# A change to a kernel

A Trainium2 kernel in Tile for eight cores. Each change is traced through the code before it is run; then its result is given, and at the end why.

## The inputs

From the reference program:

~~~python
D_MODEL = 1024
BATCH = 1
SEQ = 256
DEPTH = 2
GRID_W = 64
CTX_LEN = 256
D_MIX = D_MODEL
NA_HEADS = 8
NA_HEAD_DIM = 64
NA_WIDTH = NA_HEADS * NA_HEAD_DIM
NA_KR = 8
NA_KC = 16
DN_HEAD_DIM = 128
DN_WIDTH = D_MIX - NA_WIDTH
DN_HEADS = DN_WIDTH // DN_HEAD_DIM
DN_CONV = 5
DN_CHUNK = 64
ROPE_THETA = 10000.0
D_FF_DENSE = 2816
N_EXPERTS = 8
TOP_K = 2
D_FF_EXPERT = 3584
N_DENSE = (DEPTH + 1) // 2
N_MOE = DEPTH // 2
DEEPNORM_ALPHA = (2.0 * DEPTH) ** 0.25
DEEPNORM_BETA = (8.0 * DEPTH) ** -0.25
P_IN = 3 * NA_WIDTH + 4 * DN_WIDTH + 4 * DN_HEADS
LN_EPS = 1e-5
RMS_EPS = 1e-6
kernel_name = 'hybrid_natten_gdn_moe_diffusion_block'
_drawn_inputs = setup_float32
def setup_float32(seed: int = 0) -> dict:
    key = jax.random.key(0)
    ks = jax.random.split(key, 32)
    f32 = jnp.float32
    D = D_MODEL
    def nrm(k, shape, s):
        return jax.random.normal(k, shape, f32) * s
    dt = jnp.exp(jax.random.uniform(ks[9], (DEPTH, 2, DN_HEADS), f32, math.log(1e-3), math.log(1e-1)))
    return {
        'x': nrm(ks[0], (BATCH, SEQ, D), 1.0),
        'c': nrm(ks[1], (BATCH, D), 1.0),
        'ctx': nrm(ks[2], (BATCH, CTX_LEN, D), 1.0),
        'c_ctx': nrm(ks[3], (D,), 1.0),
        'w_mod': nrm(ks[4], (DEPTH, D, 6 * D), 0.5 * D ** -0.5),
        'b_mod': nrm(ks[5], (DEPTH, 6 * D), 0.02),
        'w_in': nrm(ks[6], (DEPTH, D, P_IN), D ** -0.5),
        'dn_conv_w': nrm(ks[7], (DEPTH, DN_CONV, 3 * DN_WIDTH), DN_CONV ** -0.5),
        'dn_a_log': jnp.log(jax.random.uniform(ks[8], (DEPTH, 2, DN_HEADS), f32, 1.0, 16.0)),
        'dn_dt_bias': dt + jnp.log(-jnp.expm1(-dt)),
        'dn_norm_g': 1.0 + nrm(ks[10], (DEPTH, DN_HEAD_DIM), 0.02),
        'na_rpb': nrm(ks[11], (DEPTH, NA_HEADS, 2 * NA_KR - 1, 2 * NA_KC - 1), 0.1),
        'na_out_g': 1.0 + nrm(ks[12], (DEPTH, NA_WIDTH), 0.02),
        'w_out': nrm(ks[13], (DEPTH, D_MIX, D), DEEPNORM_BETA * D_MIX ** -0.5),
        'ln1_g': 1.0 + nrm(ks[14], (DEPTH, D), 0.02),
        'ln1_b': nrm(ks[15], (DEPTH, D), 0.02),
        'ln2_g': 1.0 + nrm(ks[16], (DEPTH, D), 0.02),
        'ln2_b': nrm(ks[17], (DEPTH, D), 0.02),
        'ffn_w_gate': nrm(ks[18], (N_DENSE, D, D_FF_DENSE), D ** -0.5),
        'ffn_w_up': nrm(ks[19], (N_DENSE, D, D_FF_DENSE), D ** -0.5),
        'ffn_w_down': nrm(ks[20], (N_DENSE, D_FF_DENSE, D), DEEPNORM_BETA * D_FF_DENSE ** -0.5),
        'moe_router': nrm(ks[21], (N_MOE, D, N_EXPERTS), D ** -0.5),
        'moe_w_gate': nrm(ks[22], (N_MOE, N_EXPERTS, D, D_FF_EXPERT), D ** -0.5),
        'moe_w_up': nrm(ks[23], (N_MOE, N_EXPERTS, D, D_FF_EXPERT), D ** -0.5),
        'moe_w_down': nrm(ks[24], (N_MOE, N_EXPERTS, D_FF_EXPERT, D), DEEPNORM_BETA * D_FF_EXPERT ** -0.5),
    }
def setup_float32(seed=0):
    import zlib
    import numpy as np
    out = dict(_drawn_inputs(seed))
    spreads = {}
    factors = {'b_mod': 3.564, 'dn_a_log': 4.161, 'dn_norm_g': 44.786, 'na_rpb': 8.0, 'na_out_g': 26.511}
    for name, (base, spread) in spreads.items():
        noise = np.random.default_rng([zlib.crc32(name.encode()), seed]).standard_normal(out[name].shape)
        drawn = base * np.exp(spread * noise) if base else spread * noise
        out[name] = __import__('jax').numpy.asarray(drawn.astype(out[name].dtype))
    for name, factor in factors.items():
        out[name] = (out[name] * factor).astype(out[name].dtype)
    return out
def setup_inputs():
    return {k: jnp.asarray(v).astype(jnp.bfloat16) for k, v in setup_float32(0).items()}
~~~

## The kernel

This version passes the check below. Parts that the changes do not touch are left out, as marked.

~~~python
import math
from contextlib import ExitStack
import ml_dtypes
import numpy as np
import concourse.bass as bass
import concourse.tile as tile
from concourse import mybir
BF = mybir.dt.bfloat16
F32 = mybir.dt.float32
AF = mybir.ActivationFunctionType
OP = mybir.AluOpType
AX = mybir.AxisListType
RG = [list(range(8))]
C8 = ("core_a", "core_b", "hbm")
ALPHA = 4.0 ** 0.25
# ... lines 16 to 27 left out
def _consts():
    i = np.arange(128)
    ident = np.eye(128)
# ... lines 31 to 42 left out
    iota = np.tile(np.arange(256)[None, :], (128, 1))
    cb = np.concatenate([ident, ones, flip, mrev, low, iota], 1).astype(ml_dtypes.bfloat16)
# ... lines 45 to 72 left out
def _body(nc, tc, ins, outs, es):
    pid = nc.partition_id()
    d = pid % 2
    h = pid // 2
    V, S, G, T = nc.vector, nc.scalar, nc.gpsimd, nc.tensor
    dma = nc.sync.dma_start
# ... lines 79 to 83 left out
    cp = es.enter_context(tc.sbuf_pool(name="cp", bufs=1))
    mm = es.enter_context(tc.sbuf_pool(name="mm", bufs=1))
    pp = es.enter_context(tc.psum_pool(name="pp", bufs=8))
    KB8 = 8192
    WB = 13 * KB8
    def M(name, shape, dt, off):
        return mm.tile(shape, dt, name=name, tag=name, offset=off)
    class Arena:
        def __init__(self, base, end):
            self.cur, self.end = base, end
        def tile(self, shape, dt, name=None, tag=None):
            n = int(np.prod(shape[1:])) * (2 if dt == BF else 4)
            off = self.cur
            self.cur += (n + 31) // 32 * 32
            assert self.cur <= self.end, (name, self.cur, self.end)
            return M(name, shape, dt, off)
    NOSYNC = mybir.DependencyInfo(mybir.DependencyClass.NoSync, mybir.DependencyReason.DATA)
    def after(inst, *on):
        for o in on:
            tc.add_manual_dep(inst.ins, o.ins.name, NOSYNC, reason="order on the engine")
        return inst
    EXPLN, EXPTANH, SILU = "natural_log_exp_and_others", "exp_and_others", "silu_and_others"
# ... lines 106 to 108 left out
    def gate(inst, on):
        if on is not None:
            tc.add_manual_dep(inst.ins, on.ins.name, SYNC, reason="order of loads")
        return inst
    def ps(shape, dt=F32, tag="a", bufs=4):
        return pp.tile(shape, dt, name="ps" + tag, tag=tag, bufs=bufs)
    def pn(shape, dt=F32):
        return ps(shape, dt, "n", 2)
    def warm(rhs, n):
        p = ps([128, 512], F32, "n", 2)
        for _ in range(n):
            T.matmul(p[:, 0:rhs.shape[1]], ident, rhs, start=True, stop=True)
    def pz_(shape, dt=F32):
        return ps(shape, dt, "b", 2)
    def xchg(out, in_, **pat):
        xchgs([out[:]], [(out[:], in_[:])], **pat)
# ... lines 125 to 131 left out
    def xchg2(pairs, **pat):
        with tc.collective(replica_groups=RG, shared_outs=[o for o, _ in pairs], sems=len(pairs)) as cc:
            incs = [cc.remote_dma_broadcast_einops(o, i, remote_sem=r, **pat) for r, (o, i) in zip(cc.sems, pairs)]
            for r, (o, _), n in zip(cc.sems, pairs, incs):
                cc.wait_inc(r, n, acquire=[o])
    wmp = [None, None]
    cv = cp.tile([128, 2, 8], BF, name="cv")
    dma(out=cv[:, 0, :], in_=ins["c_ctx"][:].rearrange("(k p) -> p k", p=128))
    dma(out=cv[:, 1, :], in_=ins["c"][0].rearrange("(k p) -> p k", p=128))
    cb = cp.tile([128, 1024], BF, name="cb")
# ... lines 142 to 144 left out
    ident = cb[:, 0:128]
# ... lines 146 to 148 left out
    low, iota = cb[:, 640:768], cb[:, 768:1024]
    m16T, m16N, moff = cd[:, 1024:1152], cd[:, 1152:1280], cd[:, 1280:1408]
    incl = cf[:, 0:128]
    identf, onesf, iota8 = cg[:, 0:128], cg[:, 128:256], cg[:, 256:264]
# ... lines 153 to 157 left out
    e6, e5, e46, one = (ct[:, k:k + 1] for k in range(4))
# ... lines 159 to 164 left out
    def load_wmod(l, half, on=None):
        wl = wmB if half else wmA
        src = ins["w_mod"][l].rearrange("(k p) f -> p k f", p=128)
        wl[l] = M(f"wm{'AB'[half]}{l}", [128, 8, 512 if half else 256], BF, half * 4096)
        gate(dma(out=wl[l][:], in_=src[:, :, bass.ds(2048 + pid * 512, 512) if half else bass.ds(pid * 256, 256)]), on)
    bm = cp.tile([128, 2, 6], BF, name="bm")
    def load_bmod(half):
        for l in range(2):
            src = ins["b_mod"][l, bass.ds(2048 + pid * 512, 512) if half else bass.ds(pid * 256, 256)]
            dma(out=bm[:, l, 2:6] if half else bm[:, l, 0:2], in_=src.rearrange("(m p) -> p m", p=128))
    load_wmod(0, 0)
    load_bmod(0)
    dma(out=cb[:, 0:128], in_=cb_d[:, 0:128])
    modA = [cp.tile([128, 8, 4], F32, name=f"modA{l}") for l in range(2)]
    modB = [cp.tile([128, 8, 8], F32, name=f"modB{l}") for l in range(2)]
    scv = cp.tile([128, 8, 2], BF, name="scv")
    th0 = cp.tile([128, 2, 8], F32, name="th0")
    th_ = S.activation(th0[:], cv[:], AF.Tanh, scale=0.5)
    t60 = actset(EXPLN, th_)
    V.scalar_tensor_tensor(scv[:].rearrange("p k v -> p v k"), th0[:], 1.0, cv[:], OP.add, OP.mult)
    msnd = {}
    def mod_mm(l, half):
        n, wl, o = (4, wmB, 2) if half else (2, wmA, 0)
        p = pz_([128, n, 2])
# ... lines 189 to 191 left out
        snd = cp.tile([128, 2 * n], F32, name=f"msnd{l}{half}")
        msnd[l, half] = snd
        return V.scalar_tensor_tensor(snd[:].rearrange("p (m v) -> p m v", v=2), p[:], 0.5,
                                      bm[:, l, o:o + n].unsqueeze(2).to_broadcast([128, n, 2]), OP.mult, OP.add)
    def mod_x(l, half):
        xchg((modB if half else modA)[l], msnd[l, half], repeat="R p c -> S p R c")
    def mv(l, j):
        t, o = (modA[l], j) if j < 2 else (modB[l], j - 2)
        return t[:].rearrange("p r (m v) -> p (r m) v", v=2)[:, 8 * o:8 * o + 8, :]
    xar = Arena(WB + 50 * 1024, WB + 63 * 1024)
    xn_ = xar.tile([128, 4, 1024], BF, name="xnat")
    dma(out=xn_[:, 0:2, :], in_=ins["ctx"][0].rearrange("(t p) f -> p t f", p=128))
    xo_ = xar.tile([64, 1024], BF, name="xonat")
    def load_small_w(l, eng, on=None):
        w = {}
        ld = lambda **kw: gate(eng.dma_start(**kw), on)
        w["cv"] = cp.tile([128, 3, 5], BF, name=f"wcv{l}")
        cvs = ins["dn_conv_w"][l].rearrange("j c -> c j")
        for g in (1, 0, 2):
            ld(out=w["cv"][:, g, :], in_=cvs[bass.ds(512 * g + h * 128, 128), :], allow_slow_non_contiguous=True)
        w["da"] = cp.tile([128, 2], BF, name=f"wda{l}")
        for q, nm in enumerate(("dn_dt_bias", "dn_a_log")):
            s_ = ins[nm][l].rearrange("a b -> (a b)")[bass.ds(d * 4 + h, 1)]
            ld(out=w["da"][:, q:q + 1], in_=bass.AP(tensor=s_.tensor, offset=s_.offset, ap=[[0, 128], [1, 1]]))
        w["rp"] = cp.tile([128, 2, 256], BF, name=f"wrp{l}")
        rt = ins["na_rpb"]
        for qt in range(2):
            for rr in range(2):
                r = 2 * qt + rr
                off = l * 465 + (7 - r) * 31 + 15 - 63
                ld(out=w["rp"][rr * 64:(rr + 1) * 64, qt, :].rearrange("p (a b) -> p a b", a=4),
                   in_=bass.AP(tensor=rt[0].tensor, offset=off, ap=[[1, 64], [31, 4], [1, 64]]))
        return w
    def load_in_w(l, w, soff, on=None, first=False):
        ld = lambda **kw: gate(dma(**kw), on)
        src = ins["w_in"][l].rearrange("(k p) f -> p k f", p=128)
        w["dn"] = M(f"wdn{l}", [128, 8, 384], BF, soff)
        w["vba"] = cp.tile([128, 8, 80], BF, name="wvba", tag="wvba")
        w["qk"] = M(f"wqk{l}", [128, 8, 128], BF, soff + 6144)
        def dn(g):
            ld(out=w["dn"][:, :, g * 128:(g + 1) * 128], in_=src[:, :, bass.ds(1536 + 512 * g + h * 128, 128)])
        dn(1)
        ld(out=w["vba"][:, :, 64:80], in_=src[:, :, 3584:3600])
        ld(out=w["vba"][:, :, 0:64], in_=src[:, :, bass.ds(1024 + pid * 64, 64)])
        if first:
            ld(out=cf[:], in_=cf_d[bass.ds(d * 128, 128), :])
        dn(0)
        dn(2)
        if first:
            ld(out=cd[:], in_=cd_d[bass.ds(d * 128, 128), :])
            ld(out=cg[:], in_=cg_d[:])
            ld(out=xo_[0:32, :], in_=ins["ctx"][0][bass.ds(pid * 32, 32), :])
            ld(out=xo_[32:64, :], in_=ins["x"][0][bass.ds(pid * 32, 32), :])
            ld(out=cb[:, 128:], in_=cb_d[:, 128:])
        ld(out=w["qk"][:, :, 0:64], in_=src[:, :, bass.ds(pid * 64, 64)])
        ld(out=w["qk"][:, :, 64:128], in_=src[:, :, bass.ds(512 + pid * 64, 64)])
    def load_out_w(l, w, zoff, ooff, on=None):
        ld = lambda **kw: gate(dma(**kw), on)
        src = ins["w_in"][l].rearrange("(k p) f -> p k f", p=128)
        w["z"] = M(f"wz{l}", [128, 8, 512], BF, zoff)
        ld(out=w["z"][:], in_=src[:, :, 3072:3584])
        w["o"] = M(f"wo{l}", [128, 8, 1024], BF, ooff)
        for q in range(2):
            ld(out=w["o"][:, 4 * q:4 * q + 4, :],
               in_=ins["w_out"][l][512 * q:512 * q + 512, :].rearrange("(r p) f -> p r f", p=128))
    w0 = load_small_w(0, G)
    w1 = {}
    dma(out=xn_[:, 2:4, :], in_=ins["x"][0].rearrange("(t p) f -> p t f", p=128))
    msnd0 = mod_mm(0, 0)
    mod_x(0, 0)
    load_in_w(0, w0, 4 * KB8, msnd0, True)
    vec = {}
    for nm in ("ln1_g", "ln1_b", "ln2_g", "ln2_b"):
        vec[nm] = cp.tile([128, 2, 8], BF, name="v" + nm)
    vec["dng"] = cp.tile([128, 2], BF, name="vdng")
    vec["nag"] = cp.tile([128, 2, 4], BF, name="vnag")
    dngf = cp.tile([128, 2], F32, name="dngf")
    rtr = cp.tile([128, 8, 8], BF, name="rtr")
    fw = {}
    def load_later(on):
        ld = lambda **kw: gate(dma(**kw), on)
        ld(out=vec["dng"][:], in_=ins["dn_norm_g"][:, :].rearrange("l p -> p l"), allow_slow_non_contiguous=True)
        load_wmod(0, 1, on)
        load_bmod(1)
        load_out_w(0, w0, 5 * KB8, 6 * KB8, on)
        for nm in ("ln1_g", "ln1_b", "ln2_g", "ln2_b"):
            for l in range(2):
                ld(out=vec[nm][:, l, :], in_=ins[nm][l].rearrange("(k p) -> p k", p=128), allow_slow_non_contiguous=True)
        for l in range(2):
            ld(out=vec["nag"][:, l, :], in_=ins["na_out_g"][l].rearrange("(r p) -> p r", p=128), allow_slow_non_contiguous=True)
        ld(out=rtr[:], in_=ins["moe_router"][0].rearrange("(k p) e -> p k e", p=128))
        for q, nm in enumerate(("gate", "up")):
            fw[nm] = M("f" + nm, [128, 8, 352], BF, (8 + q) * KB8)
            ld(out=fw[nm][:], in_=ins["ffn_w_" + nm][0].rearrange("(k p) f -> p k f", p=128))
# ... lines 286 to 291 stand in the diff
        E = V
        i_ = E.tensor_copy(wcf[:], w["cv"][:].rearrange("p g j -> p (g j)"))
        if on is not None:
            gate(i_, on)
        dg = M(f"dg{l}", [128, 15, 128], BF, WB + 74 * 1024)
        for q in range(15):
            E.tensor_scalar(dg[:, q, :], ident, wcf[:, q:q + 1], None, OP.mult)
        dgs.append(dg)
    def make_rp(w):
        G.tensor_tensor(w["rp"][:], w["rp"][:], mrev.unsqueeze(1).to_broadcast([128, 2, 256]), OP.add)
    ET_ = mybir.EngineType
    pe_order = lambda: tc.manual_schedule(engines={ET_.PE})
    es1 = ExitStack()
    es1.enter_context(pe_order())
    pxs = [ps([128, 2, 512], BF) for k2 in range(4)]
    for t in range(4):
        for k in range(8):
            T.transpose(pxs[k // 2][:, k % 2, t * 128:(t + 1) * 128], xn_[:, t, k * 128:(k + 1) * 128], ident)
    warm(xn_[:, 0, 0:512], 4)
    sc1p = cp.tile([128, 8, 2], F32, name="sc1p")
    g0 = V.tensor_scalar(sc1p[:], mv(0, 1), 1.0, None, OP.add)
    load_later(g0)
    hT = M("hT0", [128, 8, 512], BF, 3 * KB8)
    for k in range(8):
        for v in range(2):
            src = pxs[k // 2][:, k % 2, v * 256:(v + 1) * 256]
            dst = hT[:, k, v * 256:(v + 1) * 256]
            if v or k % 4 == 3:
                hev = V.tensor_scalar(dst, src, sc1p[:, k, v:v + 1], mv(0, 0)[:, k, v:v + 1], OP.mult, OP.add)
            else:
                S.activation(dst, src, AF.Identity, scale=sc1p[:, k, v:v + 1], bias=mv(0, 0)[:, k, v:v + 1])
    xoT = cp.tile([128, 8, 64], F32, name="xoT")
    hown = cp.tile([128, 8, 64], BF, name="hown")
    tmpo = xar.tile([128, 8, 64], F32, name="tmpo")
    def b32(ap):
        return ap.unsqueeze(3).to_broadcast([128, 8, 2, 32])
    def v4(t):
        return t[:].rearrange("p k (v t) -> p k v t", v=2)
    def own_tokens():
        p = pn([128, 8, 64], BF)
        for k in range(8):
            T.transpose(p[:, k, :], xo_[:, k * 128:(k + 1) * 128], cb[0:64, 0:64])
        V.tensor_copy(xoT[:], p[:])
        G.tensor_tensor(v4(tmpo), v4(xoT), b32(sc1p[:]), OP.mult)
        G.tensor_tensor(v4(hown), v4(tmpo), b32(mv(0, 0)), OP.add)
    dbg = DEBUG or {}
    def dump(name, ap):
        if name in dbg:
            shp = list(ap.shape)
            t = nc.dram_tensor("dbg_" + name, shp, ap.dtype, kind="ExternalOutput")
            nc.sync.dma_start(out=t[tuple(slice(None) for _ in shp)], in_=ap)
    dump("hT", hT[:])
    def mixer(l, w, rhs_all, rhs_lat, lhs_tile, h_own, hook, tset, xres, extra):
        nW = 64 if l == 0 else 32
        early = Arena(WB, WB + 13 * 1024)
        pool = Arena(WB + 13 * 1024, WB + 74 * 1024)
        late = Arena(WB, WB + 13 * 1024)
        nd = lambda nm, shape, dt=BF: pool.tile(shape, dt, name=f"{nm}_{l}")
        ne = lambda nm, shape, dt=BF: early.tile(shape, dt, name=f"{nm}_{l}")
        nl = lambda nm, shape, dt=BF: late.tile(shape, dt, name=f"{nm}_{l}")
        two = lambda nm, shape, dt: [nd(nm + "a", shape, dt), nd(nm + "b", shape, dt)]
# ... lines 353 to 359 left out
        bc = lambda m: m.unsqueeze(1).to_broadcast([128, 4, 128])
# ... lines 361 to 366 left out
        def proj(g):
            p = ps([128, 512])
# ... lines 369 to 376 left out
            for v in (1, 0):
                e_ = (V.tensor_copy if v else S.copy)(pad[:, g, v, 2:258], p[:, v * 256:(v + 1) * 256])
                ev = e_ if v else ev
            return ev if g == 1 else e_
        pe_ = proj(1)
        pv = pz_([128, 4, 80])
# ... lines 383 to 387 left out
        e_ = proj(2)
        bg = nd("bg", [128, 2, 2, 2], F32)
        ba5 = ba[:].rearrange("p (v c) w e -> p v c w e", v=2)
        for c in range(2):
            V.tensor_copy(bg[:, :, c, :].unsqueeze(2).unsqueeze(4),
                          ba5[:, :, bass.ds(d * (1 - 2 * c) + c, 1), :, bass.ds(d * 4 + h, 1)])
        bgf = bg[:].rearrange("p v c w -> p (v c) w")
        daf = nd("daf", [128, 2], F32)
        after(V.tensor_copy(daf[:], w["da"][:]), pe_)
        nea = nd("nea", [128, 1], F32)
        after(S.activation(nea[:], daf[:, 1:2], AF.Exp), tset)
        xg = nd("xg", [128, 4], F32)
        V.tensor_scalar(xg[:], bgf[:, :, 1], daf[:, 0:1], None, OP.add)
# ... lines 401 to 403 left out
        after(S.activation(ex[:], ex[:], AF.Exp, scale=-1.0), tset)
        lnx = nd("lnx", [128, 2, 4], F32)
        ln_ = after(S.activation(lnx[:], ex[:], AF.Ln, bias=one), tset)
        beta = nd("beta", [128, 4], F32)
        S.activation(beta[:], lnx[:, 0, :], AF.Exp, scale=-1.0)
# ... lines 409 to 435 left out
        for v in (1, 0):
            uf = us[v][:].rearrange("p s g c -> p (s g c)")
            for c in range(2):
# ... lines 439 to 443 left out
                pf = p[:].rearrange("p g c -> p (g c)")
                th.append(after(S.activation(thts[c][:], pf, AF.Tanh, scale=0.5), t0))
                V.scalar_tensor_tensor(uf[:, bass.ds(c * 384 + d * (384 * (1 - 2 * c)), 384)], thts[c][:], 1.0, pf, OP.add, OP.mult)
            if v == 0:
                t6 = actset(EXPLN, *th)
# ... lines 449 to 540 left out
        def ptr(jn):
            v, qt = jobs[jn]
            nk, pb = (4 if v else 2), pbs[jn % 2]
            pt = pn([128, 4, 128], BF)
# ... lines 545 to 673 left out
        xchg(nar, nas, rearrange="R p S f -> S p R f")
# ... lines 675 to 737 left out
        xchg(dnr, dns, rearrange="R p S f -> S p R f")
        def wout(half, rhs):
            py = [ps([128, 4, nW]) for _ in range(2)] if half else [ps([128, 8, nW])]
# ... lines 741 to 768 left out
        py = wout(1, dnn)
        late2.mark, late2.t6, late2.dl, late2.na = late.mark, late.t6, late.dl, late.na
# ... lines 771 to 773 left out
    def resid_ln(l, nW, xres, py, gate, tset, pool, u, A, B, out, fused=False, lo=False):
        nv = nW // 32
        zd = BF if lo else F32
        zs = pool.tile([128, 8, 2, nW], BF, name="zs" + u)
        z0 = pool.tile([128, 8, nW], F32, name="z" + u)
        r4 = lambda a: a.rearrange("p k (v t) -> p k v t", v=nv)
        z = zs[:, :, 0, :] if lo else z0[:]
        p = ps([128, 2, nW])
        k1 = 0
        for y in py:
            n, k0 = y.shape[1], k1
            k1 += n
            ks = slice(k0, k1)
            V.tensor_tensor(r4(z0[:, ks]), r4(y), gate[:, ks].unsqueeze(3).to_broadcast([128, n, nv, 32]), OP.mult)
            if fused:
                V.tensor_tensor(z[:, ks], xres[:, ks], z0[:, ks], OP.add)
            else:
                V.scalar_tensor_tensor(z[:, ks], xres[:, ks], ALPHA, z0[:, ks], OP.mult, OP.add)
            if not lo:
                V.tensor_copy(zs[:, ks, 0, :], z[:, ks])
            S.activation(zs[:, ks, 1, :], z[:, ks], AF.Square)
            for k in range(k0, k1):
                T.matmul(p[:], onesn[1024][:], zs[:, k, :, :], start=(k == 0), stop=(k == 7))
        mu = pool.tile([128, nW], zd, name="mu" + u)
        rs = pool.tile([128, nW], zd, name="rs" + u)
        st = pool.tile([128, 2, nW], F32, name="st" + u)
        S.activation(st[:, 0, :], p[:, 0, :], AF.Square)
        V.tensor_copy(mu[:], p[:, 0, :])
        V.tensor_tensor(st[:, 1, :], p[:, 1, :], st[:, 0, :], OP.subtract)
        V.tensor_scalar(st[:, 1, :], st[:, 1, :], 0.0, None, OP.max)
        after(S.activation(st[:, 1, :], st[:, 1, :], AF.Ln, bias=e5), tset)
        pool.last = S.activation(rs[:], st[:, 1, :], AF.Exp, scale=-0.5)
        u1 = pool.tile([128, 8, nW], zd, name="u1" + u)
        u2 = pool.tile([128, 8, nW], zd, name="u2" + u)
        V.tensor_tensor(u1[:], z, bw(mu[:], nW), OP.subtract)
        V.tensor_tensor(u2[:], u1[:], A, OP.mult)
        u3 = pool.tile([128, 8, nW], zd, name="u3" + u)
        V.tensor_tensor(u3[:], u2[:], bw(rs[:], nW), OP.mult)
        h_ = V.tensor_tensor(out[:], u3[:], B, OP.add)
        return u1, bw(rs[:], nW), h_
    def expand(src, nW, dt, nm):
        t = cp.tile([128, 8, nW], dt, name=nm, tag="e" + nm[-1])
        nv = nW // 32
        V.tensor_copy(t[:].rearrange("p k (v t) -> p k v t", v=nv), src.unsqueeze(3).to_broadcast([128, 8, nv, 32]))
        return t[:]
    def coefs(lm, jsh, jsc, gname, bname, lv, pool, nm):
        a = pool.tile([128, 8, 2], F32, name=nm + "a")
        b = pool.tile([128, 8, 2], F32, name=nm + "b")
        s1 = pool.tile([128, 8, 2], F32, name=nm + "s")
        V.tensor_scalar(s1[:], mv(lm, jsc), 1.0, None, OP.add)
        gv = vec[gname][:, lv, :].unsqueeze(2).to_broadcast([128, 8, 2])
        bv = vec[bname][:, lv, :].unsqueeze(2).to_broadcast([128, 8, 2])
        V.tensor_tensor(a[:], s1[:], gv, OP.mult)
        V.tensor_tensor(s1[:], s1[:], bv, OP.mult)
        V.tensor_tensor(b[:], s1[:], mv(lm, jsh), OP.add)
        if lv:
            return expand(a[:, :, 1:2], 32, F32, nm + "A"), expand(b[:, :, 1:2], 32, F32, nm + "B")
        return expand(a[:], 64, BF, nm + "A"), expand(b[:], 64, BF, nm + "B")
    def affine_x(out, z, l, pre, nW, pool, E=None):
# ... lines 833 to 835 left out
        i_ = E.tensor_tensor(out[:], z[0][:], vec[pre + "_g"][:, l, :].unsqueeze(2).to_broadcast([128, 8, nW]), OP.mult)
        after(i_, z[2])
        E.tensor_tensor(t[:], out[:], z[1], OP.mult)
        return E.tensor_tensor(out[:], t[:], vec[pre + "_b"][:, l, :].unsqueeze(2).to_broadcast([128, 8, nW]), OP.add)
    def hook0(e_):
        load_wmod(1, 0, e_)
        load_wmod(1, 1, e_)
        w1.update(load_small_w(1, nc.sync, e_))
# ... lines 844 to 846 left out
    py, xa, late = mixer(0, w0, lambda k: hT[:, k, :], None, lambda k, ti: hT[:, k, ti * 128:(ti + 1) * 128],
                         lambda k: hown[:, k, :], hook0, t60, xoT[:], extra)
    load_in_w(1, w1, 2 * KB8, late.mark)
    ca = cp
    h2 = cp.tile([128, 8, 64], BF, name="h2", tag="th")
    A1, B1 = coefs(0, 3, 4, "ln1_g", "ln1_b", 0, ca, "cA")
    z = resid_ln(0, 64, xa[:], [p[:] for p in py], mv(0, 2), late.t6, late, "m0", A1, B1, h2, fused=True, lo=True)
    far = Arena(WB + 24 * 1024, WB + 58 * 1024)
    hg = M("hg", [128, 8, 8, 64], BF, WB)
    hgv = lambda t, v: t[:].rearrange("p r k (v t) -> p r k v t", v=2)[:, :, :, v] if len(t.shape) == 4 else t[:].rearrange("p k (v t) -> p k v t", v=2)[:, :, v]
    xchg2([(hgv(hg, v), hgv(h2, v)) for v in range(2)], repeat="R p k f -> S p R k f")
    x1 = cp.tile([128, 8, 64], F32, name="x1", tag="tx")
    x1_ = affine_x(x1, z, 0, "ln1", 64, late)
    dump("x1", x1[:])
    warm(h2[:].rearrange("p k t -> p (k t)"), 5)
    t_ = actset(SILU, late.last)
    act = far.tile([128, 3, 512], BF, name="act")
    tfs = [far.tile([128, 512], F32, name=f"tf{q}") for q in range(2)]
    for f in range(3):
        n = 128 if f < 2 else 96
        pg = ps([128, 512]); pu = ps([128, 512])
        if f == 0:
            for v in range(2):
                for k in range(8):
                    T.matmul(pg[0:n, :].rearrange("p (r v t) -> p r v t", v=2, t=32)[:, :, v], fw["gate"][:, k, 0:128], hgv(hg, v)[:, :, k],
                             start=(k == 0), stop=(k == 7))
        else:
            for k in range(8):
                T.matmul(pg[0:n, :], fw["gate"][:, k, f * 128:f * 128 + n], hg[:, :, k, :], start=(k == 0), stop=(k == 7))
# ... lines 876 to 878 left out
        sil = after(S.activation(tf[0:n, :], pg[0:n, :], AF.Silu), t_)
        V.tensor_tensor(act[0:n, f, :], tf[0:n, :], pu[0:n, :], OP.mult)
        if f == 0:
# ... lines 882 to 884 left out
            xchgs([modA[1][:], modB[1][:]], [(modA[1][:], msnd[1, 0][:]), (modB[1][:], msnd[1, 1][:])], repeat="R p c -> S p R c")
            make_dg(1, w1, sil)
            make_rp(w1)
        if f == 1:
            load_out_w(1, w1, 4 * KB8, 11 * KB8, sil)
            A2, B2 = coefs(1, 0, 1, "ln2_g", "ln2_b", 0, ca, "cB")
    t6 = actset(EXPLN, sil)
    FP = [4, 2, 2]
    fps = [far.tile([128, 8, n, 64], BF, name=f"ffp{q}") for q, n in enumerate(FP)]
    frs = [far.tile([128, 8, n * 64], BF, name=f"ffr{q}") for q, n in enumerate(FP)]
    fq = [(q, m) for q, n in enumerate(FP) for m in range(n)]
    for m in range(8):
        p = ps([128, 512])
# ... lines 898 to 900 left out
        (V.tensor_copy if m % 2 else S.copy)(fps[fq[m][0]][:, :, fq[m][1], :], p[:].rearrange("p (s t) -> p s t", s=8))
    xchg2([(frs[q][:], fp_flat(fps[q])[:]) for q in range(3)], rearrange="R p S f -> S p R f")
    warm(cb[:, 0:512], 4)
    pf = [ps([128, n * 64]) for n in FP]
    for q in range(3):
        for r in range(8):
            T.matmul(pf[q][:], ident, frs[q][:, r, :], start=(r == 0), stop=(r == 7))
    far = Arena(WB, WB + 17 * 1024)
    hown1 = cp.tile([128, 8, 64], BF, name="hown1", tag="th")
    z = resid_ln(0, 64, x1[:], [p[:].rearrange("p (k t) -> p k t", t=64) for p in pf], mv(0, 5), t6, far, "f0", A2, B2, hown1, lo=True)
    mw = {}
    spots = [0, 1, 5, 6, 7, 8, 9, 10, 2, 3, 4] + [19, 20, 20.875, 21.75] + [11, 12]
    def mload(i, on=None):
        e, q = divmod(i, 3)
        off = int(spots[i % 17] * KB8)
        if q == 2:
            t = M(f"mw{i}", [128, 4, 1024], BF, off)
            G.memset(t[0:64, 3, :], 0.0)
            src = ins["moe_w_down"][0, e]
            gate(dma(out=t[:, 0:3, :], in_=src[0:384, :].rearrange("(k p) f -> p k f", p=128)), on)
            gate(dma(out=t[64:128, 3, :], in_=src[384:448, :]), on)
            mw[i] = t
            return
        else:
            t = M(f"mw{i}", [128, 8, 448], BF, off)
            src = ins["moe_w_up" if q else "moe_w_gate"][0, e].rearrange("(k p) f -> p k f", p=128)
        gate(dma(out=t[:], in_=src), on)
        mw[i] = t
    hT1 = M("hT1", [128, 8, 2, 8, 32], BF, 3 * KB8)
    ho4 = hown1[:].rearrange("p k (v t) -> p k v t", v=2)
    warm(hown1[:].rearrange("p k t -> p (k t)"), 8)
    xchg2([(hT1[:, :, v], ho4[:, :, v]) for v in (1, 0)], repeat="R p k f -> S p k R f")
    x2 = cp.tile([128, 8, 64], F32, name="x2", tag="tx")
    affine_x(x2, z, 0, "ln2", 64, far)
# ... lines 935 to 941 stand in the diff
    py, xa, late = mixer(1, w1, lambda k: hT1f[:, k, :], lambda k: hT1f[:, k, 256:512],
                     lambda k, ti: hT1f[:, k, ti * 128:(ti + 1) * 128], lambda k: hown1[:, k, 32:64], hook1, far.last,
                         x2[:, :, 32:64], [])
    mload(8, late.na)
    for i in (10, 9, 11):
        mload(i, late.dl)
# ... lines 948 to 960 stand in the diff
    warm(h2b[:].rearrange("p k t -> p (k t)"), 12)
    pl = ps([128, 2, 8])
    for c in range(2):
        for k in range(8):
            T.matmul(pl[:, c, :], hg2f[:, k, c * 128:(c + 1) * 128], rtr[:, k, :], start=(k == 0), stop=(k == 7))
    lg = ep.tile([128, 2, 8], F32, name="lg")
    lg_ = V.tensor_copy(lg[:], pl[:])
    for i in range(12, 17):
        mload(i, lg_)
    hn = ep.tile([128, 2, 8, 128], BF, name="hn")
    for c in range(2):
        p = ps([128, 8, 128], BF)
        for k in range(8):
            T.transpose(p[:, k, :], hg2f[:, k, c * 128:(c + 1) * 128], ident)
        S.copy(hn[:, c], p[:])
    m8 = ep.tile([128, 2, 8], F32, name="m8")
    ix = ep.tile([128, 2, 8], mybir.dt.uint32, name="ix")
    for c in range(2):
        V.max_with_indices(m8[:, c, :], ix[:, c, :], lg[:, c, :])
    ixf = ep.tile([128, 2, 2], F32, name="ixf")
    V.tensor_copy(ixf[:], ix[:, :, 0:2])
    oh = ep.tile([128, 2, 2, 2, 8], BF, name="oh")
    i8 = iota8.unsqueeze(1).to_broadcast([128, 4, 8])
    xb = ixf[:].rearrange("p c j -> p (c j)").unsqueeze(2).to_broadcast([128, 4, 8])
    for q, op in enumerate((OP.is_equal, OP.is_gt)):
        V.tensor_tensor(oh[:, q].rearrange("p c j e -> p (c j) e"), i8, xb, op)
    sl_ = ep.tile([128, 2, 2, 8], BF, name="sel")
    V.tensor_tensor(sl_[:], oh[:, :, :, 0, :], oh[:, :, :, 1, :], OP.add)
    pq = ps([128, 6, 8])
    def acc(out, terms):
        for n_, (a_, b_) in enumerate(terms):
            T.matmul(out, a_, b_, start=(n_ == 0), stop=(n_ == len(terms) - 1))
    s0_, s1_, c0_, c1_ = (sl_[:, q, c, :] for q in range(2) for c in range(2))
    acc(pq[:, 2, :], [(onesb, s0_), (onesb, s1_)])
    acc(pq[:, 3, :], [(onesb, c0_), (onesb, c1_)])
    acc(pq[:, 4, :], [(low, s0_)])
    acc(pq[:, 5, :], [(low, s1_), (onesb, s0_)])
    acc(pq[:, 0, :], [(low, s0_), (onesb, c0_), (onesb, c1_)])
    acc(pq[:, 1, :], [(low, s1_), (onesb, s0_), (onesb, c0_), (onesb, c1_)])
    cnt = ep.tile([128, 2, 8], mybir.dt.int32, name="cnt")
    V.tensor_scalar(cnt[:, 0, :], pq[:, 2, :], 40.0, None, OP.max)
    sf = ep.tile([128, 2, 8], F32, name="sf")
    V.tensor_copy(sf[:], sl_[:, 0])
    posl = ep.tile([128, 2, 8], F32, name="posl")
    cl_ = V.tensor_copy(posl[:], pq[:, 4:6, :])
    V.tensor_copy(cnt[:, 1, :], pq[:, 3, :])
    cwhy = "token counts: 256 tokens choose two experts each, each expert at most once"
    _, wreg = nc.values_load_multi_w_load_instructions(cnt[0:1, 0, :], engines=[ET_.PE, ET_.Activation, ET_.DVE],
                                                       min_val=40, max_val=256, skip_runtime_bounds_check_because=cwhy)
    _, oreg = nc.values_load_multi_w_load_instructions(cnt[0:1, 1, :], engines=[ET_.Pool], min_val=0, max_val=512,
# ... lines 1011 to 1016 stand in the diff
    rV = [V.shape_register(e) for e in range(8)]
    so = ep.tile([128, 2, 2, 8], F32, name="so")
    slot = ep.tile([128, 2, 2, 2], F32, name="slot")
    so_ = after(V.tensor_tensor(so[:], pq[:, 0:2, :].unsqueeze(2).to_broadcast([128, 2, 2, 8]), oh[:, 0], OP.mult), cl_)
    Pj = ep.tile([128, 2, 2, 512], BF, name="Pj")
    Pm = M("Pm", [128, 2, 512], BF, int(22.75 * KB8))
    PT = ep.tile([128, 4, 256], BF, name="PT")
    gsl = ep.tile([128, 4], F32, name="gsl")
    df = ep.tile([128, 2, 2], F32, name="df")
    gh = ep.tile([128, 2, 2, 2], BF, name="gh")
    def combine(e, on):
        if e == 2:
            after(V.tensor_reduce(slot[:, 0], so[:], AX.X, OP.add), on)
            after(V.tensor_scalar(slot[:, 1], slot[:, 0], -256.0, None, OP.add), on)
        if 2 <= e < 6:
            c, j = divmod(e - 2, 2)
            for hf in range(2):
                after(V.tensor_scalar(Pj[:, j, c, hf * 256:(hf + 1) * 256], iota, slot[:, hf, c, j:j + 1], None,
                                      OP.is_equal), on)
        if e in (3, 5):
            c = e // 4
# ... lines 1038 to 1045 stand in the diff
        if e == 6:
            combine_mm()
    def combine_mm():
        pg_ = ps([128, 4, 2])
        for b_ in range(4):
            n_ = 0
            for c in range(2):
                for j in range(2):
                    T.matmul(pg_[:, b_, :], Pj[:, j, c, b_ * 128:(b_ + 1) * 128], gh[:, c, j, :], start=(n_ == 0), stop=(n_ == 3))
                    n_ += 1
        V.tensor_reduce(gsl[:], pg_[:], AX.X, OP.add)
        ppt = ps([128, 4, 2, 128], BF)
        for b_ in range(4):
# ... lines 1059 to 1064 stand in the diff
    Pes = [M(f"Pe{i}", [128, 2, 256], BF, (11 + i) * KB8 + 7168) for i in range(2)]
    stg = [ep.tile([128, 8, 256], BF, name=f"stg{i}") for i in range(2)]
    fpx = ep.tile([128, 8, FW], BF, name="fpx")
    sls = [tp.tile([128, 2, 256], BF, name=f"sl{i}") for i in range(2)]
    uls = [tp.tile([128, 2, 256], BF, name=f"ul{i}") for i in range(2)]
    for t in sls + uls + stg:
        gate(G.memset(t[:], 0.0), lg_)
# ... lines 1072 to 1081 stand in the diff
        for k2 in range(4):
            p = pn([128, 2, 256])
            for j in range(2):
                for c in range(2):
                    T.matmul(p[:, j, :].shape_from_register(rT[e]), hn[:, c, 2 * k2 + j, :],
                             Pe[:, c, :].shape_from_register(rT[e]), start=(c == 0), stop=(c == 1))
            dst = hs[:, 2 * k2:2 * k2 + 2, :]
            if k2 % 2:
                lastV[0] = V.tensor_copy(dst.shape_from_register(rV[e]), p[:].shape_from_register(rV[e]))
            else:
                lastS[0] = S.activation(dst.shape_from_register(rS[e]), p[:].shape_from_register(rS[e]), AF.Copy)
# ... lines 1093 to 1098 stand in the diff
                for j in range(2):
                    f = 2 * f2 + j
                    for k in range(8):
                        T.matmul(p[:, j, :].shape_from_register(rT[e]), w_[:, k, FO[f]:FO[f] + 128],
                                 hs[:, k, :].shape_from_register(rT[e]), start=(k == 0), stop=(k == 7))
                if w_ is wg:
                    yield
            sl, ul = sls[f2], uls[f2]
            last.sil = after(S.activation(sl[:].shape_from_register(rS[e]), pg[:].shape_from_register(rS[e]), AF.Silu), tS)
            V.tensor_copy(ul[:].shape_from_register(rV[e]), pu[:].shape_from_register(rV[e]))
            last.mul = V.tensor_tensor(mact[:, 2 * f2:2 * f2 + 2, :], sl[:], ul[:], OP.mult)
            yield
    def down(e):
        wd, mact, st = mw[3 * e + 2], macts[e % 2], stg[e % 2]
        for m2 in range(4):
            p = pz_([128, 2, 256])
            for j in range(2):
                for f in range(4):
# ... lines 1117 to 1128 stand in the diff
        for i in range(17 + 3 * e, min(20 + 3 * e, 24)):
            mload(i)
    class last:
        pass
    def run(*gens):
# ... lines 1134 to 1142 stand in the diff
        if e < 6:
            run(down(e - 1), dispatch(e + 2))
        else:
            run(down(e - 1))
        combine(e, last.mul)
    run(down(7))
    sil = last.sil
    t6 = actset(EXPLN, sil)
# ... lines 1151 to 1189 stand in the diff
        self.ap = ap
    def __getitem__(self, k):
        return self.ap
def fp_flat(t):
    return _View(t[:].rearrange("p s k t -> p s (k t)"))
def _re(pf, n):
    return _View(pf[:].rearrange("p (k t) -> p k t", t=n))
~~~

## The check

Each version is built for the chip and then run in the instruction-level simulator with its race detector on. The run must end, and the outputs must be finite and agree with the reference within bounds. A version can fail by a data race, a semaphore race, a deadlock, NaN or inf, wrong values, a read of memory that it has not written, or a refusal by the build. The simulator fills memory that was never written with NaN and refuses most reads of bytes that still belong to an earlier tile. Tile gives a tile its slot at its first write; tiles of one tag take their slots in the order in which the code first writes them, while other ready work may be reordered; a deadlock over slots is found when the kernel is built.

## Change 1, to the kernel above

~~~diff
--- before.py
+++ after.py
@@ -286,6 +286,10 @@
         fw["down"] = M("fdown", [128, 3, 1024], BF, 10 * KB8)
         ld(out=fw["down"][:, 0:2, :], in_=ins["ffn_w_down"][0][0:256, :].rearrange("(k p) f -> p k f", p=128))
         ld(out=fw["down"][0:96, 2, :], in_=ins["ffn_w_down"][0][256:352, :])
+    def load_rows(lnr, on):
+        for q, nm in enumerate(("ln2_g", "ln2_b")):
+            s_ = ins[nm][1][bass.ds(pid * 128, 128)]
+            gate(dma(out=lnr[:, q, :], in_=bass.AP(tensor=s_.tensor, offset=s_.offset, ap=[[0, 128], [1, 128]])), on)
     dgs = []
     def make_dg(l, w, on=None):
         wcf = cp.tile([128, 15], F32, name=f"wcf{l}")
@@ -935,7 +939,9 @@
     dump("x2", x2[:])
     A3, B3 = coefs(1, 3, 4, "ln1_g", "ln1_b", 1, ca, "cC")
     hT1f = hT1[:].rearrange("p k v r t -> p k (v r t)")
+    lnr = M("lnr", [128, 2, 128], BF, 7 * KB8 + 7168)
     def hook1(e_):
+        load_rows(lnr, e_)
         for i in range(8):
             mload(i, e_)
     es1.enter_context(pe_order())
@@ -948,13 +954,14 @@
     h2b = cp.tile([128, 8, 32], BF, name="h2b")
     z = resid_ln(1, 32, xa[:], [p[:] for p in py], mv(1, 2)[:, :, 1:2], late.t6, late, "m1", A3, B3, h2b, fused=True)
     es1.close()
-    A4, B4 = (expand(vec[nm][:, 1, :].unsqueeze(2), 32, F32, q) for nm, q in (("ln2_g", "tailA"), ("ln2_b", "tailB")))
-    ep = Arena(WB, WB + 6 * KB8)
-    hg2 = ep.tile([128, 8, 8, 32], BF, name="hg2")
-    xchg(hg2, h2b, repeat="R p k f -> S p R k f" if False else "R p k f -> S p k R f")
+    ep = Arena(WB + 4096, WB + 6 * KB8)
+    hg2 = M("hg2", [128, 8, 8, 32], BF, WB + 74 * 1024)
+    xchg(hg2, h2b, repeat="R p k f -> S p k R f")
     x3 = cp.tile([128, 8, 32], F32, name="x3")
     ax_ = affine_x(x3, z, 1, "ln1", 32, late)
     dump("x3", x3[:])
+    x3r = M("x3r", [128, 8, 32], F32, KB8 + 7168)
+    xchg(x3r, x3, rearrange="R p S f -> S p R f")
     hg2f = hg2[:].rearrange("p k r t -> p k (r t)")
     tS = actset(SILU, late.last)
     es1.enter_context(pe_order())
@@ -1011,6 +1018,8 @@
                                                        skip_runtime_bounds_check_because=cwhy)
     _, o7 = nc.values_load_multi_w_load_instructions(cnt[0:1, 1, 7:8], engines=[ET_.DVE], min_val=256, max_val=512,
                                                      skip_runtime_bounds_check_because=cwhy)
+    _, o7s = nc.values_load_multi_w_load_instructions(cnt[0:1, 1, 7:8], engines=[ET_.Activation], min_val=256, max_val=512,
+                                                      skip_runtime_bounds_check_because=cwhy)
     FW = 768
     rT = [T.shape_register(e) for e in range(8)]
     rS = [S.shape_register(e) for e in range(8)]
@@ -1038,8 +1047,10 @@
             after(V.tensor_tensor(Pm[:, c], Pj[:, 0, c], Pj[:, 1, c], OP.add), on)
         if e == 2:
             after(V.tensor_tensor(df[:, :, 0], m8[:, :, 0], m8[:, :, 1], OP.subtract), on)
-            after(S.activation(df[:, :, 0], df[:, :, 0], AF.Tanh, scale=0.5), tS)
-            V.tensor_scalar(df[:, :, 1], df[:, :, 0], -0.5, 0.5, OP.mult, OP.add)
+        if e == 3:
+            after(S.activation(df[:, :, 0], df[:, :, 0], AF.Tanh, scale=0.5), tS, last.sil)
+        if e == 4:
+            after(V.tensor_scalar(df[:, :, 1], df[:, :, 0], -0.5, 0.5, OP.mult, OP.add), on)
             V.tensor_scalar(df[:, :, 0], df[:, :, 0], 0.5, 0.5, OP.mult, OP.add)
             V.tensor_copy(gh[:, :, :, 0], df[:])
             V.tensor_tensor(gh[:, :, :, 1], df[:], gh[:, :, :, 0], OP.subtract)
@@ -1059,6 +1070,16 @@
             for c in range(2):
                 T.transpose(ppt[:, b_, c, :], Pm[:, c, b_ * 128:(b_ + 1) * 128], ident)
         S.copy(PT[:], ppt[:].rearrange("p b c t -> p b (c t)"))
+        gcol = ep.tile([128, 1], F32, name="gcol")
+        V.tensor_copy(gcol[:], modB[1][:].rearrange("p r (m v) -> p (r m) v", v=2)[:, bass.ds(24 + pid, 1), 1])
+        px = ps([128, 3, 128])
+        T.matmul(px[:, 2, :], gcol[:].to_broadcast([128, 128]), identf, start=True, stop=True)
+        for c in range(2):
+            T.matmul(px[:, c, :], x3r[:, 4 * c:4 * c + 4, :].rearrange("p r t -> p (r t)"), identf, start=True, stop=True)
+        V.tensor_copy(grow[:], px[:, 2, :])
+        V.tensor_scalar(x3n[:], px[:, 0:2, :], ALPHA, None, OP.mult)
+    grow = M("grow", [128, 128], F32, 7 * KB8 + 7680)
+    x3n = M("x3n", [128, 2, 128], F32, 10 * KB8 + 7168)
     tp = Arena(WB, WB + 4 * 1024)
     macts = [ep.tile([128, 4, 256], BF, name=f"mact{i}") for i in range(2)]
     hss = [ep.tile([128, 8, 256], BF, name=f"hs{i}") for i in range(2)]
@@ -1072,10 +1093,12 @@
     FO = [0, 128, 256, 320]
     lastS, lastV = [None], [None]
     order = lambda i, l_: after(i, l_[0]) if l_[0] is not None and hasattr(i, "ins") else i
+    def make_pe(e):
+        for c in range(2):
+            lastV[0] = order(V.tensor_scalar(Pes[e % 2][:, c, :], iota, posl[:, c, e:e + 1], sf[:, c, e:e + 1],
+                                             OP.is_equal, OP.mult), lastV)
     def dispatch(e):
         Pe, hs = Pes[e % 2], hss[e % 2]
-        for c in range(2):
-            order(V.tensor_scalar(Pe[:, c, :], iota, posl[:, c, e:e + 1], sf[:, c, e:e + 1], OP.is_equal, OP.mult), lastV)
         T.move_shape([rT[e]], [[(1, wreg[e])]])
         for E_, r_, l_ in ((S, rS, lastS), (V, rV, lastV)):
             order(E_.move_shape([r_[e]], [[(1, wreg[e]), (256, 2)]]), l_)
@@ -1093,6 +1116,8 @@
             yield
     def gate_up(e):
         wg, wu, mact, hs = mw[3 * e], mw[3 * e + 1], macts[e % 2], hss[e % 2]
+        if e < 6:
+            make_pe(e + 2)
         for f2 in range(2):
             pg = ps([128, 2, 256]); pu = ps([128, 2, 256])
             for w_, p in ((wg, pg), (wu, pu)):
@@ -1117,12 +1142,13 @@
                     T.matmul(p[:, j, :].shape_from_register(rT[e]), wd[:, f, (2 * m2 + j) * 128:(2 * m2 + j + 1) * 128],
                              mact[:, f, :].shape_from_register(rT[e]), start=(f == 0), stop=(f == 3))
             dst = st[:, 2 * m2:2 * m2 + 2, :]
-            if m2 == 3:
+            if e == 7:
+                V.tensor_copy(fpx[:, 2 * m2, bass.ds(o7[0], 256)], p[:, 0, :])
+                S.copy(fpx[:, 2 * m2 + 1, bass.ds(o7s[0], 256)], p[:, 1, :])
+            elif m2 == 3:
                 V.tensor_copy(dst.shape_from_register(rV[e]), p[:].shape_from_register(rV[e]))
             else:
                 S.activation(dst.shape_from_register(rS[e]), p[:].shape_from_register(rS[e]), AF.Copy)
-            if e == 7 and m2 % 2:
-                V.tensor_copy(fpx[:, 2 * m2 - 2:2 * m2 + 2, bass.ds(o7[0], 256)], st[:, 2 * m2 - 2:2 * m2 + 2, :])
             yield
         if e < 7:
             G.tensor_copy(fpx[:, :, bass.ds(oreg[e], 256)], st[:])
@@ -1134,9 +1160,15 @@
         gens = list(gens)
         while gens:
             gens = [g_ for g_ in gens if next(g_, gens) is not gens]
+    def pair(a, b):
+        for g_ in (a, b, a, b, a, b, b, a):
+            next(g_)
+        run(a, b)
+    make_pe(0)
+    make_pe(1)
     run(dispatch(0))
-    run(gate_up(0), dispatch(1))
-    run(gate_up(1), dispatch(2))
+    pair(gate_up(0), dispatch(1))
+    pair(gate_up(1), dispatch(2))
     run(down(0), dispatch(3))
     for e in range(2, 8):
         run(gate_up(e))
@@ -1151,39 +1183,42 @@
     tp = Arena(WB, WB + 12 * 1024)
     frm = [tp.tile([128, 8, 256], BF, name=f"frm{q}") for q in range(2)]
     xchg2([(frm[q][:], fpx[:, :, 256 * q:256 * q + 256]) for q in range(2)], rearrange="R p S f -> S p R f")
-    warm(cb[:, 0:512], 10)
-    ysb = tp.tile([128, 512], BF, name="ysb")
+    warm(cb[:, 0:512], 5)
     yn = tp.tile([128, 4, 128], BF, name="yn")
-    py = ps([128, 256])
+    py = [ps([128, 128]) for _ in range(2)]
     for q in range(2):
-        pf = ps([128, 256])
-        for r in range(8):
-            T.matmul(pf[:], ident, frm[q][:, r, :], start=(r == 0), stop=(r == 7))
-        S.copy(ysb[:, q * 256:q * 256 + 128], pf[:, 0:128])
-        V.tensor_copy(ysb[:, q * 256 + 128:q * 256 + 256], pf[:, 128:256])
-        pt = pz_([128, 2, 128], BF)
+        pt = pz_([128, 2, 128])
         for b_ in range(2):
-            T.transpose(pt[:, b_, :], ysb[:, (2 * q + b_) * 128:(2 * q + b_ + 1) * 128], ident)
-        V.tensor_tensor(yn[:, 2 * q:2 * q + 2], pt[:], gsl[:, 2 * q:2 * q + 2].unsqueeze(2).to_broadcast([128, 2, 128]), OP.mult)
+            for r in range(8):
+                T.matmul(pt[:, b_, :], frm[q][:, r, b_ * 128:(b_ + 1) * 128], ident, start=(r == 0), stop=(r == 7))
+        for b_ in range(2):
+            V.scalar_tensor_tensor(yn[:, 2 * q + b_, :], pt[:, b_, :], gsl[:, 2 * q + b_:2 * q + b_ + 1], grow[:], OP.mult, OP.mult)
     for b_ in range(4):
-        T.matmul(py[:], yn[:, b_, :], PT[:, b_, :], start=(b_ == 0), stop=(b_ == 3))
-    yo = tp.tile([128, 8, 32], F32, name="yo")
-    V.tensor_copy(yo[:], py[:].rearrange("p (s t) -> p s t", s=8))
-    yr = cp.tile([128, 8, 32], F32, name="yr")
-    xchg(yr, yo, rearrange="R p S f -> S p R f")
+        for c in range(2):
+            T.matmul(py[c][:], PT[:, b_, c * 128:(c + 1) * 128], yn[:, b_, :], start=(b_ == 0), stop=(b_ == 3))
     ep = Arena(WB + 12 * 1024, WB + 6 * KB8)
-    xo = ep.tile([128, 8, 32], BF, name="xo")
-    resid_ln(1, 32, x3[:], [yr[:]], mv(1, 5)[:, :, 1:2], t6, ep, "f1", A4, B4, xo)
-    pt = [ps([32, 4, 128], BF) for _ in range(2)]
-    for k in range(8):
-        T.transpose(pt[k // 4][:, k % 4, :], xo[:, k, :], ident)
-    on = ep.tile([32, 1024], BF, name="on")
-    for q in range(2):
-        (V.tensor_copy if q else S.copy)(on[:, q * 512:(q + 1) * 512], pt[q][:].rearrange("p a b -> p (a b)"))
-    og = [ep.tile([32, 8, 512], BF, name=f"og{q}") for q in range(2)]
-    xchg2([(og[q][:], on[:, q * 512:(q + 1) * 512]) for q in range(2)], repeat="R p f -> S p R f")
-    for q in range(2):
-        dma(out=outs[0][0].rearrange("(r p) f -> p r f", p=32)[:, :, q * 512:(q + 1) * 512], in_=og[q][:])
+    zt = ep.tile([128, 2, 128], F32, name="zt")
+    bs = ep.tile([128, 2, 6], F32, name="bs")
+    bsr = cp.tile([128, 2, 8, 6], F32, name="bsr")
+    for c in range(2):
+        V.tensor_tensor(zt[:, c, :], py[c][:], x3n[:, c, :], OP.add)
+        bs_ = V.bn_stats(bs[:, c, :], zt[:, c, :])
+    xchg(bsr, bs, repeat="R p c f -> S p c R f")
+    mvr = ep.tile([128, 2, 2], F32, name="mvr")
+    ag_ = [V.bn_aggr(mvr[:, c, :], bsr[:, c].rearrange("p r f -> p (r f)")) for c in range(2)]
+    rs = ep.tile([128, 2], F32, name="rsr")
+    after(S.activation(rs[:], mvr[:, :, 1], AF.Ln, bias=e5), t6)
+    S.activation(rs[:], rs[:], AF.Exp, scale=-0.5)
+    u = ep.tile([128, 2, 128], F32, name="ut")
+    on = ep.tile([128, 2, 128], BF, name="on")
+    for c in range(2):
+        after(V.scalar_tensor_tensor(u[:, c, :], zt[:, c, :], mvr[:, c, 0:1], lnr[:, 0, :], OP.subtract, OP.mult), ag_[1])
+    for c in range(2):
+        V.scalar_tensor_tensor(on[:, c, :], u[:, c, :], rs[:, c:c + 1], lnr[:, 1, :], OP.mult, OP.add)
+    og = [ep.tile([128, 8, 128], BF, name=f"og{q}") for q in range(2)]
+    xchg2([(og[c][:], on[:, c, :]) for c in range(2)], repeat="R p f -> S p R f")
+    for c in range(2):
+        dma(out=outs[0][0][c * 128:(c + 1) * 128, :], in_=og[c][:].rearrange("p r f -> p (r f)"))
     es1.close()
 class _View:
     def __init__(self, ap):
~~~

### Trace

1. Hunks in order.
- `load_rows`: DMA of two 128-element slices of `ln2_g`/`ln2_b` into `lnr`.
- `lnr` at 7*KB8+7168, loaded from `hook1`.
- `A4,B4` removed; `ep` starts at WB+4096; `hg2` moves to WB+74K; new exchange `x3` to `x3r` at KB8+7168.
- New Activation register `o7s`.
- The gate computation is split over e = 2, 3, 4.
- `combine_mm` gains `gcol`, `px`, `grow`, `x3n`.
- `make_pe` is split out of `dispatch` and called from `gate_up`.
- `down(7)` copies PSUM `p` straight into `fpx`.
- `pair` interleaves generators.
- The tail uses token-major matmuls, `bn_stats`, the exchange `bsr`, and new `og`.

2. Does `lnr` land in weights? It takes 2*128*2 = 512 bytes, slot 7 bytes 7168..7680. Slot 7 holds i=4 (q=1) and i=21 (q=0), each 8*448*2 = 7168 bytes. The full 8192-byte `q == 2` tiles are at other spots. `wo0` covered slots 6 and 7, but its last reads belong to layer 0. The source is row 1, offset `pid * 128`, with partition step 0. A source may repeat. Content is right for core pid.

3. The other gaps. `grow` takes 7680..8192 of slot 7. `x3r` takes 1024 bytes after i=1 and i=18, both 7168. `x3n` takes 1024 bytes in slot 10 after i=7, also 7168, and `fdown` ended at 6144. All fit without touching a weight tile.

4. `hg2` occupies 182272..186368 and `Pm` starts at 22.75*8192 = 186368, so they meet without overlap. But `mw14` sits at 178176..186368. Can its load destroy `hg2` before the `hn` transposes, which come later in the code? A release depends on all accessors of `hg2`, so `mw14` has to wait for the transposes; those do not need `mw14`. Could the ungated `G.memset` of `mw14` claim the bytes before `hg2` is written? Its code position follows the `hg2` exchange. If such memsets ran ahead freely, `mw2` in slot 5 would claim its space before the gated `wz0` at start, and the given kernel would not build. An inversion is therefore unlikely, though not closed by a printed rule.

5. `ep` space. Small tiles come to 864 bytes plus `gcol` 32. Large ones: `hn` 4096, `Pj` 4096, `PT` 2048, `macts` 4096, `hss` 8192, `stg` 8192, `fpx` 12288, in all 43008. The sum is 43904 against 49152-4096 = 45056. It fits among printed allocations.

6. `x3r`: block s of core r's `x3` goes to core s at r, giving feature 128s+p and tokens 32r+t. The fp32 product with `identf` turns c=0 into tokens 0..127 and c=1 into 128..255. `gcol` picks index 24+pid with v=1, which is `mv(1,5)` block pid. Broadcast as stationary against identity, it yields row f equal to `gcol[f]` on every partition. `px` is 1536 bytes, one bank, with single-matmul groups. Values agree with `ALPHA`*x3 plus gate times y.

7. `make_pe`: the first calls fill Pes[0] and Pes[1]. `gate_up(0)` rewrites Pes[0] for expert 2 after `dispatch(0)` has been run; `gate_up(1)` rewrites Pes[1] after `dispatch(1)`. Middle: `gate_up(3)` writes expert 5 after `dispatch(3)`, which ran beside `down(0)`. Last: `gate_up(5)` writes expert 7 before `down(4), dispatch(7)`. `pair` advances each generator four times; `gate_up` has 2*2 yields, and `dispatch` yields within its `k2` loop of four. No exhaustion is seen.

8. The gate split: `last.sil` exists by `combine(3)`, and `gh` is finished at e=4 before `combine_mm` at e=6. Closed by that order.

9. `down(7)`. The matmul output is `p[:, j, :].shape_from_register(rT[e])`, where the register holds `wreg[e]`, the token count clipped below at 40. The new read is
`V.tensor_copy(fpx[:, 2 * m2, bass.ds(o7[0], 256)], p[:, 0, :])`
and likewise on S with `p[:, 1, :]`. These carry no shape register and read all 256 columns. What wrote columns wreg[7]..255 of this `p`? With 512 choices over eight experts the count is typically near 64. For a count of 64, the matmuls write columns 0..63 of each half and columns 64..255 have no writer in this tile.

10. Can something else cover these columns? `p = pz_([128, 2, 256])` is a fresh tile in tag "b" with two buffers for each m2. It gets no memset; the memsets cover `sls + uls + stg`, all SBUF. At m2=0 the slot last served an earlier `pz_` tile; at m2=2 it served this expert's m2=0, again written only in the first 64 columns. The Trainium skill's PSUM page says clearing acts on has-written bits and not on data, so `start=(f == 0)` does not initialize the remaining columns. The removed path copied the counted part into `st` and read the zeroed `st` in full; that protection is gone.

11. Would those columns harm the output? Expert 7 starts at 512-count, so with count at least 40 the surplus lands in `fpx` columns 512 onward, while the exchange sends 0..511. The numeric result is unharmed; the read itself is the problem, since those bytes hold an earlier tile's data or were never written. That it would be refused follows from the check's stated rule.

12. V and S read two halves of one bank in `down(7)`. Two engines on one bank collide even as readers, but Tile serializes same-bank pairs of two engines within a tensor. No finding.

13. Tail. `pt` runs two complete groups one after the other in one bank; `py[0]` and `py[1]` are separate tiles, so their interleaved groups do not clear each other. `zt` at WB+12288 overlaps the end of `Pj` and start of `PT` (13056); it waits for the last `py` matmul, which needs nothing of `zt`. `bsr[:, c]` gives 8*6 = 48 statistics with equal counts, so mean and variance cover 1024 features. `og[c][p, R, f]` flattens to feature 128R+f, matching the output rows.

14. Weighing. Layout, exchanges and arithmetic hold on the printed lines; step 4 leaves a small ordering doubt. The full-width read of `p` in `down(7)` occurs on every schedule whenever expert 7 has under 256 tokens, and nothing printed writes those columns for that tile. The forecast is a refused read of unwritten or foreign PSUM bytes. The remaining chance of passing rests on the simulator treating the tile as wholly written.

Verdict before the run: it reads memory that it has not written, or goes out of bounds (chance of passing: 27 in 100).

### Result

The version read memory that it had not written, or went out of bounds.

~~~text
concourse.bass_interp.WorkerFailure: Worker process crashed during simulation: 1 (exit code 1), 8 (exit code 1)
Worker 1 raised RuntimeError: Attempt to read data for psum tensor psb_3758 (id: 261) accessed memory that's potentially conflicting with
- psb_2053 (line 114, id: 142)
~~~

## Trying a fix

Steps 9 and 10 found this fault: `psb_3758` (id 261) is tag "b" `p` of `down(7)`, filled to `wreg[7]` columns and read over 256; the rest still belongs to `psb_2053` (id 142). The repair stages counted columns in zeroed `st`; V and S then copy halves onward.

~~~diff
--- before.py
+++ after.py
@@ -1143,11 +1143,11 @@
                              mact[:, f, :].shape_from_register(rT[e]), start=(f == 0), stop=(f == 3))
             dst = st[:, 2 * m2:2 * m2 + 2, :]
-            if e == 7:
-                V.tensor_copy(fpx[:, 2 * m2, bass.ds(o7[0], 256)], p[:, 0, :])
-                S.copy(fpx[:, 2 * m2 + 1, bass.ds(o7s[0], 256)], p[:, 1, :])
-            elif m2 == 3:
+            if m2 == 3:
                 V.tensor_copy(dst.shape_from_register(rV[e]), p[:].shape_from_register(rV[e]))
             else:
                 S.activation(dst.shape_from_register(rS[e]), p[:].shape_from_register(rS[e]), AF.Copy)
+            if e == 7:
+                V.tensor_copy(fpx[:, 2 * m2, bass.ds(o7[0], 256)], st[:, 2 * m2, :])
+                S.copy(fpx[:, 2 * m2 + 1, bass.ds(o7s[0], 256)], st[:, 2 * m2 + 1, :])
             yield
         if e < 7:
~~~

Each PSUM read now takes only the counted columns, and the full-width reads take `stg[1]`, which was set to zero and holds at most older finite rows past the count. No tile or byte is added. V and S keep writing separate rows of `fpx` after the staging copy. The main risk is a fault hidden in the tail after `down(7)`, with its new `bn_stats` exchange and `ep` overlaps, which the stopped workers had not reached. Chance of passing: 80 in 100.

The patched version passed the check.

The run confirms that the reads past the counted columns were the fault and that the rest of the change passes the check; the version was not run on a chip. The patch cures the fault, because `stg[1]` is defined in full. It gives up the direct copy from PSUM into `fpx` but keeps the two-engine split through `o7s`. Clearing each `p` of `down(7)` before its matmuls would be another place to mend.

## Why change 1 failed

The rule that decides the case is that most reads of a tile, in PSUM as in SBUF, the copies here among them, may take only bytes written for that tile. It comes from the check, and `start=` does not satisfy it. Before the change the full-width read was of `st`, which a memset had initialized.

On a chip only stale values would be read: the Trainium skill's PSUM page says unwritten bytes keep old data, and the surplus stays out of the columns sent.

The trace in hindsight. The forecast was right. One step has a false word: step 6 says row f equals `gcol[f]` on every partition, but the matmul against `identf` puts `gcol[f]` in column f, so each row holds the whole of `gcol`, as the multiply by `grow` needs. Steps 9 and 10 decided the case, and step 11 rightly kept the refused read apart from the numeric result. Recounted and agreeing: the 43904 of 45056 bytes in step 5, the 182272 to 186368 range in step 4, four advances per generator in step 7, and `Pj` ending at 13056 in step 13. Step 4 left the order of the memset open, but a rule closes it: of tiles placed by offset that overlap, Tile keeps the first writes in program order, and each waits for the last use of the tiles written earlier on its bytes. The memset of `mw14` therefore follows the `hn` transposes that read `hg2`.

To carry over. When a copy out of PSUM is moved from a memset staging tile to the matmul's own tile, compare the columns the matmuls write under a shape register with the columns the copy reads. `start=` clears bits, not data, so it initializes none of the others.
